# A change to a kernel

A Trainium2 kernel in Tile for eight cores. Each change is traced through the code before it is run; then its result is given, and at the end why.

## The inputs

From the reference program:

~~~python
D_MODEL = 1024
BATCH = 1
SEQ = 512
DEPTH = 2
D_MIX = D_MODEL
W_GROUP = D_MIX // 4
HEAD_DIM = 64
ROT_DIM = HEAD_DIM // 4
ROPE_THETA = 500000.0
Q_BLOCK = 128
EPS = 1e-6
DSA_HEADS = W_GROUP // HEAD_DIM
IDX_HEADS = 8
IDX_DIM = 32
IDX_ROT = IDX_DIM // 4
DSA_TOPK = 256
NSA_HEADS = W_GROUP // HEAD_DIM
CMP_LEN = 32
CMP_STRIDE = 16
SLC_BLOCK = 64
SLC_TOPN = 16
WINDOW = 512
CONV_WIDTH = 3
POOL_GROUPS = 4
POOL_WINDOWS = (2, 4, 8, 16)
POOL_CH = W_GROUP // POOL_GROUPS
D_IN = sum(w for _, w in IN_SPLITS)
kernel_name = "hybrid_parallel_dsa_nsa_conv_pool"
take_rows = jax.vmap(lambda a, i: a[i])
_drawn_inputs = setup_float32
def setup_float32(seed: int = 0) -> dict:
    key = jax.random.key(0)
    ks = jax.random.split(key, 11)
    f32 = jnp.float32
    x = jax.random.normal(ks[0], (BATCH, SEQ, D_MODEL), f32)
    norm_w = 1.0 + 0.1 * jax.random.normal(ks[1], (DEPTH, D_MODEL), f32)
    w_in = jax.random.normal(ks[2], (DEPTH, D_MODEL, D_IN), f32) * D_MODEL ** -0.5
    w_out = jax.random.normal(ks[3], (DEPTH, D_MIX, D_MODEL), f32) * D_MIX ** -0.5
    conv_w = jax.random.normal(ks[4], (DEPTH, CONV_WIDTH, W_GROUP), f32) * CONV_WIDTH ** -0.5
    pe_cmp = 0.02 * jax.random.normal(ks[5], (DEPTH, CMP_LEN, HEAD_DIM), f32)
    w_cmp_k = jax.random.normal(ks[6], (DEPTH, CMP_LEN * HEAD_DIM, HEAD_DIM), f32) * (CMP_LEN * HEAD_DIM) ** -0.5
    w_cmp_v = jax.random.normal(ks[7], (DEPTH, CMP_LEN * HEAD_DIM, HEAD_DIM), f32) * (CMP_LEN * HEAD_DIM) ** -0.5
    pool_w = jax.random.normal(ks[8], (DEPTH, POOL_GROUPS, POOL_CH, POOL_CH), f32) * POOL_CH ** -0.5
    pool_scale = 1.0 + 0.1 * jax.random.normal(ks[9], (DEPTH, W_GROUP), f32)
    final_norm_w = 1.0 + 0.1 * jax.random.normal(ks[10], (D_MODEL,), f32)
    return {"x": x, "norm_w": norm_w, "w_in": w_in, "w_out": w_out, "conv_w": conv_w,
            "pe_cmp": pe_cmp, "w_cmp_k": w_cmp_k, "w_cmp_v": w_cmp_v, "pool_w": pool_w,
            "pool_scale": pool_scale, "final_norm_w": final_norm_w}
def setup_float32(seed=0):
    import zlib
    import numpy as np
    out = dict(_drawn_inputs(seed))
    spreads = {}
    factors = {'pe_cmp': 8.0}
    for name, (base, spread) in spreads.items():
        noise = np.random.default_rng([zlib.crc32(name.encode()), seed]).standard_normal(out[name].shape)
        drawn = base * np.exp(spread * noise) if base else spread * noise
        out[name] = __import__('jax').numpy.asarray(drawn.astype(out[name].dtype))
    for name, factor in factors.items():
        out[name] = (out[name] * factor).astype(out[name].dtype)
    return out
def setup_inputs():
    return {k: jnp.asarray(v).astype(jnp.bfloat16) for k, v in setup_float32(0).items()}
~~~

## The kernel

This version passes the check below. Parts that the changes do not touch are left out, as marked.

~~~python
import ml_dtypes
import numpy as np
import concourse.bass as bass
from concourse.replica_groups import get_cc_xor_peer_info
from concourse import mybir
BF = mybir.dt.bfloat16
F32 = mybir.dt.float32
ALU = mybir.AluOpType
ACT = mybir.ActivationFunctionType
AX = mybir.AxisListType
GROUPS = [list(range(8))]
NEG = -1e30
EPS = 1e-6
DEP = 4
L, D, T = 2, 1024, 512
CMP_N = 31
WINS = (2, 4, 8, 16)
NOSYNC = mybir.DependencyInfo(mybir.DependencyClass.NoSync, mybir.DependencyReason.DATA)
SYNC = mybir.DependencyInfo(mybir.DependencyClass.Sync, mybir.DependencyReason.DATA)
def input_shard_spec():
    return {}
BCOL, FCOL = {}, {}
def _layout(cols, widths):
    off = 0
    for n, w in widths:
        cols[n] = (off, off + w)
        off += w
    return off
NB0 = _layout(BCOL, [("ident", 128), ("ones", 128)])
NB = NB0 + _layout({}, [])
_b = dict(BCOL)
_off = NB0
for _n, _w in (("eq16", 16), ("ind", 4), ("cml", 256), ("et", 64), ("cmpm", 64), ("E", 384), ("perm", 64)):
    BCOL[_n] = (_off, _off + _w)
    _off += _w
NB = _off
NF = _layout(FCOL, [("cs", 48), ("ccos", 32), ("csin", 32), ("winv", 4), ("swap", 128), ("corr", 128), ("pair", 128)])
def _tables():
    q, j = np.meshgrid(np.arange(4), np.arange(16), indexing="ij")
    f32 = np.zeros((8, 128, NF), np.float32)
    b16 = np.zeros((8, 128, NB), np.float32)
    keys = np.arange(512)
    def cs(pos, half):
        inv = 500000.0 ** (-np.arange(half, dtype=np.float32) / np.float32(half))
        ang = pos.astype(np.float32)[:, None] * inv[None, :].astype(np.float32)
        c, s = np.cos(ang), np.sin(ang)
        return np.concatenate([c, c], 1), np.concatenate([-s, s], 1)
    eye = np.eye(128, dtype=np.float32)
    lanes = np.arange(128)
    def put(tab, cols, c, name, off, val, rows=slice(None)):
        a = cols[name][0] + off
        tab[c, rows, a : a + val.shape[-1]] = val
    for c in range(8):
        t = (128 * q + 16 * c + j).reshape(-1)
        c8, s8 = cs(t, 8)
        c4, s4 = cs(t, 4)
        put(f32, FCOL, c, "cs", 0, np.concatenate([c8, s8, c4, s4], 1), slice(0, 64))
        cc, sc = cs(16 * np.arange(32) + 31, 8)
        put(f32, FCOL, c, "ccos", 0, np.concatenate([cc.T, np.ones((48, 32))], 0), slice(0, 64))
        put(f32, FCOL, c, "csin", 0, np.concatenate([sc.T, np.zeros((48, 32))], 0), slice(0, 64))
        perm = np.zeros((64, 64))
        for i in range(16):
            perm[(i + 8) % 16, i] = 1
        put(b16, BCOL, c, "perm", 0, perm, slice(0, 64))
        for ch in range(2):
            lo, hi = WINS[2 * ch], WINS[2 * ch + 1]
            win = np.where(lanes < 64, lo, hi).astype(np.float32)
            put(f32, FCOL, c, "winv", 2 * ch, (1.0 / win)[:, None])
            put(f32, FCOL, c, "winv", 2 * ch + 1, np.where(lanes < 64, 0.0, 1.0 / win)[:, None])
            put(f32, FCOL, c, "corr", 64 * ch, win[:, None] / np.minimum(t[None, :] + 1, win[:, None]))
        put(f32, FCOL, c, "swap", 0, eye[(lanes + 64) % 128])
        put(f32, FCOL, c, "pair", 0, (lanes[:, None] % 64 == lanes[None, :] % 64) / 1024.0)
        put(b16, BCOL, c, "ident", 0, eye)
        put(b16, BCOL, c, "ones", 0, np.full((128, 128), 1.0 / 1024))
        r64 = np.arange(64)
        put(b16, BCOL, c, "eq16", 0, (r64[:, None] % 16 == np.arange(16)[None, :]) / 16.0, slice(0, 64))
        put(b16, BCOL, c, "ind", 0, (r64[:, None] // 16 == np.arange(4)[None, :]) * 1.0, slice(0, 64))
        for half in range(2):
            ks = keys[256 * half : 256 * half + 256]
            put(b16, BCOL, c, "cml", 0, np.where(ks[None, :] <= t[:, None], 0, NEG), slice(64 * half, 64 * half + 64))
        for par in range(2):
            put(b16, BCOL, c, "et", 32 * par, (np.arange(32)[None, :] == lanes[:, None] % 16 + 16 * par) * 1.0)
        for tl in range(2):
            rows = t[32 * tl : 32 * tl + 32]
            n = np.arange(32)
            ok = (16 * n[None, :] + 31 <= rows[:, None]) & (n[None, :] < CMP_N)
            put(b16, BCOL, c, "cmpm", 32 * tl, np.tile(np.where(ok, 0, NEG), (4, 1)))
        for e, (tl, half) in enumerate(((0, 0), (1, 0), (1, 1))):
            base = 64 * half + 32 * tl
            m = np.zeros((128, 128))
            for h in range(4):
                for r in range(32):
                    m[base + r, 32 * h + r] = 1
            put(b16, BCOL, c, "E", 128 * e, m)
    return f32, b16.astype(ml_dtypes.bfloat16)
def bc(ap, axis, n):
    v = ap.unsqueeze(axis)
    shape = list(v.shape)
    shape[axis] = n
    return v.to_broadcast(shape)
class Planner:
    def __init__(self):
        self.events, self.now, self.held, self.freed, self.urgent = {}, 0.0, set(), {}, set()
    def mark(self, name):
        self.events[name] = self.now
    def unlock(self, name):
        self.held.remove(name)
        self.freed[name] = self.now
    def run(self, streams, keep_warm):
        free = {}
        live = [[0.0, rank, g, next(g, None)] for rank, g in enumerate(streams)]
        while True:
            best = None
            for st in live:
# ... lines 115 to 129 left out
                else:
                    start = max(st[0], free.get(want[0], 0.0))
                key = (start - (0.5 if st[1] in self.urgent else 0.0), st[1])
                if best is None or key < best[0]:
                    best = (key, st, start)
# ... lines 135 to 152 left out
def kernel(tc, ins, outs):
    nc = tc.nc
    out = outs[0]
    pid = nc.partition_id()
    tf, tb16 = _tables()
    f32_dram = nc.inline_tensor(tf)
    b16a_dram = nc.inline_tensor(np.ascontiguousarray(tb16[0, :, :NB0]))
    b16b_dram = nc.inline_tensor(np.ascontiguousarray(tb16[:, :, NB0:]))
    with (
        tc.sbuf_pool(name="sb", bufs=1) as sb,
        tc.psum_pool(name="ps", bufs=1) as ps,
    ):
        def S(shape, dt, name, tag=None, bufs=1):
            return sb.tile(shape, dt, name=name, tag=tag or name.split("_")[0], bufs=bufs)
        def P(shape, dt, name, tag, bufs):
            return ps.tile(shape, dt, name=name, tag=tag, bufs=bufs)
        V, A, G, M = nc.vector, nc.scalar, nc.gpsimd, nc.tensor
        dma = nc.sync.dma_start
        A.preload_act_table_set("natural_log_exp_and_others")
        epsc = S([128, 1], F32, "epsc")
# ... lines 173 to 175 left out
        def after(d, *on):
            for o in on:
                tc.add_manual_dep(d.ins, o.ins.name, SYNC, reason="paced load")
        def behind(i, *on):
            for o in on:
                tc.add_manual_dep(i.ins, o.ins.name, NOSYNC, reason="issue order")
            return i
# ... lines 183 to 189 left out
        for l in range(L):
            wi_.append(S([128, 8, 3380], BF, f"win{l}"))
            wo.append(S([128, 8, 1024], BF, f"wo{l}"))
            pw.append(S([128, 2, 128], BF, f"pw{l}"))
            wc.append(S([128, 4, 128], BF, f"wc{l}"))
            G.memset(wc[l][:], 0.0)
        vrow2 = S([16, 128], BF, "vrow2")
# ... lines 197 to 201 left out
        for q in range(4):
            (nc.scalar, nc.sync)[q % 2].dma_start(out=xr[16 * q : 16 * q + 16, :], in_=xv[q, bass.ds(pid, 1)].rearrange("o j d -> (o j) d"))
        A.dma_start(out=vrow2[0:12, :], in_=ins["conv_w"].rearrange("l j (c p) -> (l j c) p", p=128))
        A.dma_start(out=vrow2[12:16, :], in_=ins["pool_scale"].rearrange("l (c p) -> (l c) p", p=128))
        bulk = []
        def load(dst, src, *on):
            d = dma(out=dst, in_=src)
            if len(bulk) >= DEP:
                after(d, bulk[-DEP])
                behind(d, bulk[-1])
            after(d, *on)
            bulk.append(d)
        def load_w(l, a, b, *on):
            st = (4 if b - a > 300 else 8) // (2 if on else 1)
            for k in range(0, 8, st):
                load(wi_[l][:, k : k + st, a:b], wv[l][:, k : k + st, a:b], *on)
        load(wi_[0][:, 4:8, 256:680], wv[0][:, 4:8, 256:680])
        dma(out=b16[:, NB0:NB], in_=b16b_dram[bass.ds(pid, 1)].rearrange("o p f -> (o p) f"))
        f32 = S([128, NF], F32, "f32")
        dma(out=f32[:], in_=f32_dram[bass.ds(pid, 1)].rearrange("o p f -> (o p) f"))
        load_w(0, 1192, 1588)
        load_w(0, 936, 1192)
# ... lines 224 to 230 left out
        def load_cmp(l):
            for hf, nm in enumerate(("w_cmp_k", "w_cmp_v")):
                v = ins[nm][l].rearrange("(a c t d) e -> a c d t e", a=2, c=8, t=2)
                for a in range(2):
                    dma(out=wc[l][64 * hf : 64 * hf + 64, 2 * a : 2 * a + 2, 64 * hf : 64 * hf + 64],
                        in_=v[a, bass.ds(pid, 1)].rearrange("o d t e -> (o d) t e"))
        def B(name, off=0, n=None):
            a, b = BCOL[name]
            return b16[:, a + off : (b if n is None else a + off + n)]
        def F(name, off=0, n=None):
            a, b = FCOL[name]
            return f32[:, a + off : (b if n is None else a + off + n)]
        ident, ones = B("ident"), B("ones")
        E = {(0, 0): B("E", 0, 128), (1, 0): B("E", 128, 128), (1, 1): B("E", 256, 128)}
        cml = B("cml")
        def keep_warm(n, tag="mmB"):
            if n > 0:
                d = P([128, 512], F32, f"warm{len(warmed)}", tag, 2 if tag == "S" else 1)
                warmed.append(d)
                for _ in range(n):
                    M.matmul(d[:, 0:256], lhsT=ident, rhs=b16[:, 0:256], start=True, stop=True)
# ... lines 252 to 265 left out
        def vec_table():
            vps2 = P([128, 16], BF, "vps2", "big", 1)
            M.transpose(vps2[:], vrow2[:], ident[0:16, 0:16])
            V.tensor_copy(vec[:], vps2[:])
        def tap_tables(l):
            cdg[l] = S([128, 6, 128], BF, f"cdg{l}")
            for i in range(6):
                V.tensor_scalar(out=cdg[l][:, i, :], in0=ident, scalar1=vec[:, 6 * l + i : 6 * l + i + 1], scalar2=None, op0=ALU.mult)
        def pe_table():
            pps = P([128, 64], BF, "pps", "big", 1)
            M.transpose(pps[:], perow[:], ident[0:64, 0:64])
            A.copy(peT[:], pps[:])
            G.tensor_copy(pesel[:], peT[:].rearrange("p (a j) -> p a j", j=16)[:, :, bass.ds(2 * pid, 2)])
        def pool_tables(l):
            pwf[l] = S([128, 2, 128], BF, f"pwf{l}")
            pwu[l] = S([128, 2, 128], BF, f"pwu{l}")
            for ch in range(2):
                G.tensor_scalar(out=pwf[l][:, ch, :], in0=pw[l][:, ch, :], scalar1=F("winv", 2 * ch, 1), scalar2=None, op0=ALU.mult)
                G.tensor_scalar(out=pwu[l][:, ch, :], in0=pw[l][:, ch, :], scalar1=F("winv", 2 * ch + 1, 1), scalar2=None, op0=ALU.mult)
        def rope(dst, src, c2, s2, H, half, rows, name, parts=None, eng=None):
            eng = eng or V
            m1 = S([rows, H, 2 * half], F32, f"m1{name}")
            m2 = S([rows, H, 2, half], F32, f"m2{name}")
            eng.tensor_tensor(out=m1[:], in0=src, in1=bc(c2, 1, H), op=ALU.mult)
            for i in range(2):
                eng.tensor_tensor(out=m2[:, :, i, :], in0=src[:, :, half * (1 - i) : half * (1 - i) + half],
                                in1=bc(s2[:, half * i : half * i + half], 1, H), op=ALU.mult)
            m2v = m2[:].rearrange("p h a d -> p h (a d)")
            for d, lo, hi in parts or ((dst, 0, H),):
                i = eng.tensor_tensor(out=d, in0=m1[:, lo:hi], in1=m2v[:, lo:hi], op=ALU.add)
            return i
        def gather(dst, src, pat, tag, **kw):
            with tc.collective(replica_groups=GROUPS, shared_outs=[dst], sems=1, stream=tag) as cc:
                cc.remote_dma_broadcast_einops(dst, src, remote_sem=cc.sems[0], repeat=pat, **kw)
                cc.wait_inc(cc.sems[0], 16, acquire=[dst])
        def sigmoid_tail(dst, e, clamped):
            A.activation(out=e, in_=clamped, func=ACT.Exp)
            A.activation(out=e, in_=e, func=ACT.Ln, bias=1.0)
            A.activation(out=dst, in_=e, func=ACT.Exp, scale=-1.0)
        uall = S([128, 33, 64], BF, "uall")
        G.memset(uall[:], 0.0)
        for l in range(L):
            n_ = lambda s: f"{s}_{l}"
            w = wi_[l]
            last = l == L - 1
            ms_ = tc.manual_schedule(engines={mybir.EngineType.PE, mybir.EngineType.Activation, mybir.EngineType.DVE})
            ms_.__enter__()
            xw = S([128, 8, 64], BF, n_("xw"))
            sq = S([128, 8, 64], BF, n_("sq"))
            xsf = xsrc.rearrange("p k r -> p (k r)")
            for k in (0, 4):
                V.tensor_tensor(out=xw[:, k : k + 4], in0=xsrc[:, k : k + 4], in1=bc(nwT[:, 8 * l + k : 8 * l + k + 4], 2, 64), op=ALU.mult)
            A.activation(out=sq[:], in_=xsrc, func=ACT.Square)
            if l == 0:
                vec_table()
            def proj(t, off, lo, hi, start, stop, ks=range(8)):
                for k in ks:
                    M.matmul(t[:, off : off + hi - lo], lhsT=xw[:, k, :], rhs=w[:, k, lo:hi],
                             start=start and k == 0, stop=stop and k == 7)
# ... lines 325 to 342 left out
            def rcopy(dst, src, s=None):
                A.activation(out=dst, in_=src, func=ACT.Copy, scale=r[:] if s is None else s)
            p1 = P([64, 512], F32, n_("p1"), "mmB", 1)
            def proj1(ks):
                for k in ks:
                    for off, lo, hi in ((0, 1192, 1576), (384, 256, 320), (448, 1576, 1588)):
                        M.matmul(p1[:, off : off + hi - lo], lhsT=xw[:, k, :], rhs=w[:, k, lo:hi],
                                 start=k == 0 and off == 0, stop=k == 7 and off == 448)
# ... lines 351 to 367 left out
            kimine = S([32, 64], BF, n_("kimine"))
            kie = V.tensor_tensor(out=kimine[:], in0=kips[:], in1=rb[0:32], op=ALU.mult)
            kiall = S([32, 8, 64], BF, n_("kiall"))
            gather(kiall[:], kimine[:], "R p f -> S p R f", "i")
# ... lines 372 to 374 left out
            X = S([64, 8, 16], BF, n_("X"))
            V.tensor_tensor(out=X[:], in0=bc(p0[:, 352:360], 2, 16), in1=bc(B("eq16")[0:64], 1, 8), op=ALU.mult)
            V.tensor_scalar(out=csr[:, 0:32], in0=F("cs", 0, 32)[0:64], scalar1=r[:], scalar2=None, op0=ALU.mult)
            qips = P([32, 8, 64], BF, n_("qips"), "big", 1)
            if last:
                proj1(range(2, 5))
            for h in range(8):
                M.transpose(qips[:, h, :], itok[:, h, :], ident[0:64, 0:64])
            qiT = S([32, 4, 8, 16], BF, n_("qiT"))
            V.tensor_copy(qiT[:], qips[:].rearrange("p h (q r) -> p q h r", q=4))
            wps = P([128, 4], F32, n_("wps"), "tp", 1)
            M.matmul(wps[:], lhsT=X[:].rearrange("p h r -> p (h r)"), rhs=B("ind")[0:64], start=True, stop=True)
            wcol = S([128, 4], F32, n_("wcol"))
            V.tensor_copy(wcol[:], wps[:])
            wsel = S([128, 4, 32], BF, n_("wsel"))
            for q in (3, 2, 1):
                wse = G.tensor_scalar(out=wsel[:, q, :], in0=B("et", 32 * (q % 2), 32), scalar1=wcol[:, q : q + 1], scalar2=None, op0=ALU.mult)
            if not last:
                tap_tables(0)
                tap_tables(1)
            proj1(range(5 if last else 0, 8))
            V.tensor_tensor(out=hT[:], in0=xw[:], in1=bc(rb[:], 1, 8), op=ALU.mult)
            scw = P([128, 256], F32, n_("scw"), "oT", 1)
            scp = scw[:]
            for ln in range(0, 128, 32):
                M.matmul(scp[ln : ln + 32, :], lhsT=ident[:, ln : ln + 32], rhs=cml, start=True, stop=ln == 64,
                         tile_position=(0, ln))
            xhi = S([128, 512], BF, n_("xhi"))
            xlo = S([128, 512], BF, n_("xlo")) if last else None
            A.copy(xhi[:], xsf)
            if last:
                xres = S([128, 512], F32, n_("xres"))
                A.copy(xres[:], xsf)
            p2 = P([64, 512], F32, n_("p2"), "mmA", 1)
            ktok = S([64, 384], BF, n_("ktok"))
            G.memset(ktok[:, 192:256], 0.0)
            k3 = p1[:, 128:512].rearrange("p (h d) -> p h d", d=128)
            kt3 = ktok[:, 0:192].rearrange("p (h d) -> p h d", d=64)
            rope(kt3[:, :, 0:16], k3[:, :, 0:16], csr[:, 0:16], csr[:, 16:32], 3, 8, 64, n_("k"))
            def ktok_rest():
                rcopy(kt3[:, :, 16:64], k3[:, :, 16:64])
                rcopy(ktok[:, 256:384], p1[:, 0:128])
            gcl = S([64, 12], F32, n_("gcl"))
            kiq = kiall[:].rearrange("p r (q j) -> p q r j", j=16)
            lgs = {}
            for q in (3, 2, 1):
                nk = 128 * (q + 1)
                lgs[q] = P([128, 512], F32, n_(f"lg{q}"), *(("tp", 1) if q == 1 else ("S", 2)))
                M.matmul(lgs[q][:, 0:nk], lhsT=qiT[:, q].rearrange("p h r -> p (h r)"), rhs=kiq[:, 0 : q + 1], start=True, stop=True)
            for q in (3, 2, 1):
                nk = 128 * (q + 1)
                rl = S([128, 512], BF, n_(f"rl{q}"), "rl", 3)
                if q != 2:
                    A.activation(out=rl[:, 0:nk], in_=lgs[q][:, 0:nk], func=ACT.Relu)
                else:
                    V.tensor_scalar(out=rl[:, 0:nk], in0=lgs[q][:, 0:nk], scalar1=0.0, scalar2=None, op0=ALU.max)
                for half in range(2 if q > 1 else 1):
                    ln = 64 * half + 32 * (q // 2)
                    n = min(nk - 256 * half, 256)
                    M.matmul(scp[ln : ln + 32, 0:n], lhsT=wsel[:, q, :], rhs=rl[:, 256 * half : 256 * half + n],
                             start=False, stop=q == 1 or q == 2, tile_position=(0, ln))
            ktok_rest()
            kps = P([128, 3, 64], BF, n_("kps"), "big", 1)
            for s in range(3):
                M.transpose(kps[:, s, :], ktok[:, 128 * s : 128 * s + 128], ident[0:64, 0:64])
            kmine = S([128, 192], BF, n_("kmine"))
            A.copy(kmine[:], kps[:].rearrange("p s t -> p (s t)"))
            rcopy(vtok[:, 64:192].rearrange("p (s d) -> p s d", d=64), k3[:, 0:2, 64:128])
            A.activation(out=gcl[:], in_=p1[:, 448:460], func=ACT.Copy, scale=r8[:, 1:2])
            G.tensor_scalar(out=gcl[:], in0=gcl[:], scalar1=80.0, scalar2=None, op0=ALU.min)
            if l == 0:
                pe_table()
            kall = S([128, 8, 192], BF, n_("kall"))
            vall = S([128, 4, 192], BF, n_("vall"))
            gather(kall[:], kmine[:], "R p f -> S p R f", "k")
            gather(vall[:], vtok[:], "R (q j) f -> S (R j) q f", "v", sizes={"q": 4})
            if last:
                behind(G.tensor_tensor(out=xlo[:], in0=xres[:], in1=xhi[:], op=ALU.subtract), wse)
            sc = S([128, 256], F32, n_("sc"))
            def keysT(lo, hi, s, nq):
                return kall[lo:hi, :, 64 * s : 64 * s + 64].rearrange("p r (q j) -> p q r j", j=16)[:, 0:nq]
            if last:
                for k in (4, 6):
                    load(wi_[1][:, k : k + 2, 1844:2356], wv[1][:, k : k + 2, 1844:2356], kie)
            for a, b in (((0, 256),) if l == 0 else ()) + ((1844, 2356), (2356, 2868), (2868, 3380), (1588, 1844), (680, 936))[l:]:
                load_w(l, a, b, kie)
                if l == 0 and a in (1844, 680):
                    load_cmp(a == 680)
            def load_out(*on):
                for a in (4, 6, 2, 0):
                    load(wo[l][:, a : a + 2], ins["w_out"][l, 128 * a : 128 * a + 256].rearrange("(k p) n -> p k n", p=128), *on)
            if not last:
                load_out()
            if l == 0:
                for a, b in ((256, 680), (1192, 1588), (936, 1192), (0, 256)):
                    load_w(1, a, b)
                load(wi_[1][:, 0:4, 1844:2356], wv[1][:, 0:4, 1844:2356])
            pool_tables(l)
            if last:
                fnw2 = S([128, 512], BF, "fnw2")
            plan = Planner()
            plan.urgent |= {3, 4}
            mark, unlock = plan.mark, plan.unlock
            at = (dict(q=0.8, kv=6.0, cd1=4.0, cd2=7.8, cd3=11.0, g0=13.0, wo=18.0) if l == 0
                  else dict(q=0.3, kv=4.6, cd1=0.5, cd2=3.6, cd3=8.3, g0=11.6, wo=17.0))
            selb = S([128, 256], BF, n_("selb"))
            def th_sel():
                srt = S([128, 128], F32, n_("srt"))
                sw = S([128, 128], F32, n_("sw"))
                mg = S([128, 128], F32, n_("mg"))
                thr = S([128, 1], F32, n_("thr"))
                CUT = 96
                wk = [S([128, 256], F32, n_("wk0")), S([128, 256], F32, n_("wk1"))]
                cur = scw
                for i in range(16):
                    yield "D", 0.335
                    V.max(out=srt[:, 8 * i : 8 * i + 8], in_=cur[:])
                    if i < 15:
                        yield "D", 0.335
                        V.match_replace(out=wk[i % 2][:], in_to_replace=srt[:, 8 * i : 8 * i + 8], in_values=cur[:], imm_value=-3e38)
                        cur = wk[i % 2]
                    if 8 * i + 8 == CUT:
                        for lo in (0, 64):
                            yield "P", 0.3
                            G.tensor_copy(sw[lo : lo + 64, 0:CUT], srt[64 - lo : 128 - lo, 0:CUT])
                    if i == 14:
                        yield "D", 0.2
                        V.tensor_tensor(out=mg[:, 128 - CUT : CUT], in0=srt[:, 128 - CUT : CUT], in1=sw[:, 128 - CUT : CUT][:, ::-1], op=ALU.max)
                    if i == 0:
                        yield "A", 0.3
                        A.copy(sc[:], scw[:])
                        mark("scw")
                for lo in (0, 64):
                    yield "D", 0.08
                    V.tensor_copy(sw[lo : lo + 64, CUT:128], srt[64 - lo : 128 - lo, CUT:128])
                yield "D", 0.1
                V.tensor_tensor(out=mg[:, CUT:128], in0=srt[:, CUT:128], in1=sw[:, 0 : 128 - CUT][:, ::-1], op=ALU.max)
                yield "D", 0.1
                V.tensor_tensor(out=mg[:, 0 : 128 - CUT], in0=srt[:, 0 : 128 - CUT], in1=sw[:, CUT:128][:, ::-1], op=ALU.max)
                yield "D", 0.2
                V.tensor_reduce(out=thr[:], in_=mg[:], axis=AX.X, op=ALU.min)
                yield "D", 0.26
                V.tensor_scalar(out=selb[:], in0=sc[:], scalar1=thr[:], scalar2=NEG, op0=ALU.is_lt, op1=ALU.mult)
                mark("selb")
            qaT = S([64, 2, 4, 32], BF, n_("qaT"))
            qbT = S([128, 2, 4, 32], BF, n_("qbT"))
            gcol = S([128, 2, 3], F32, n_("gcol"))
            def th_q():
                plan.held.add("mmA")
                q8 = p2[:].rearrange("p (h d) -> p h d", d=64)
                qq = S([64, 8, 64], BF, n_("qq"))
                qrot = S([64, 8, 16], F32, n_("qrot"))
                yield "at", at["q"]
                yield "PE", 1.2
                proj(p2, 256, 936, 1192, True, False)
                yield "PE", 1.2
                proj(p2, 0, 0, 256, False, True)
                yield "A", 0.22
                rcopy(qrot[:], q8[:, :, 0:16], r8[:, 0:1])
                yield "A", 0.45
                rcopy(qq[:, :, 16:64], q8[:, :, 16:64], r8[:, 0:1])
                unlock("mmA")
                yield "P", 1.5
                rope(qq[:, :, 0:16], qrot[:], F("cs", 0, 16)[0:64], F("cs", 16, 16)[0:64], 8, 8, 64, n_("q"), eng=G)
                yield "lock", "tp"
                yield "PE", 0.6
                qps = P([128, 8, 64], BF, n_("qps"), "tp", 1)
                for h in range(8):
                    for half in range(2 if h >= 4 else 1):
                        M.transpose(qps[64 * half : 64 * half + 64, h, :], qq[:, h, :], ident[0:64, 0:64])
                yield "A", 0.26
                A.copy(qbT[:], qps[:, 4:8].rearrange("p h (t r) -> p t h r", t=2))
                mark("qb")
                gsg = S([64, 12], BF, n_("gsg"))
                ge = S([64, 12], F32, n_("ge"))
                yield "A", 0.3
                sigmoid_tail(gsg[:], ge[:], gcl[:])
                yield "A", 0.26
                A.copy(qaT[:], qps[0:64, 0:4].rearrange("p h (t r) -> p t h r", t=2))
                mark("qa")
                unlock("tp")
                yield "lock", "tp"
                yield "PE", 0.2
                gps = P([128, 2, 3], F32, n_("gps"), "tp", 1)
                for t in range(2):
                    for h in range(4):
                        M.matmul(gps[32 * h : 32 * h + 32, t, :], lhsT=ident[0:64, 32 * t : 32 * t + 32],
                                 rhs=gsg[:, 3 * h : 3 * h + 3], start=True, stop=True)
                yield "A", 0.06
                A.copy(gcol[:], gps[:])
                mark("gcol")
                unlock("tp")
            kcT = S([64, 32], BF, n_("kcT"))
            vct = S([32, 64], BF, n_("vct"))
            def th_cmp():
                yield "at", at["kv"]
                kk = S([128, 2, 2, 32], BF, n_("kk"))
                kn = kall[:, :, 128:192].rearrange("p r (q j) -> p j q r", j=16)
                for a in range(2):
                    yield "P", 0.42
                    for t in range(2):
                        G.tensor_tensor(out=kk[:, a, t].rearrange("p (q r) -> p q r", r=8),
                                        in0=kn[:, bass.ds(2 * pid + t, 1)].rearrange("p o q r -> p (o q) r"),
                                        in1=pesel[:, 2 * l + a, t : t + 1].unsqueeze(2).to_broadcast([128, 4, 8]), op=ALU.add)
                yield "lock", "oT"
# ... lines 580 to 607 left out
                yield "P", 0.2
                G.tensor_tensor(out=km[:, 0, :], in0=cT[0:64, :], in1=F("ccos")[0:64], op=ALU.mult)
                yield "D", 0.1
                V.tensor_tensor(out=km[:, 1, :], in0=kr, in1=F("csin")[0:64], op=ALU.mult)
                yield "P", 0.2
                G.tensor_tensor(out=kcT[:], in0=km[:, 0, :], in1=km[:, 1, :], op=ALU.add)
# ... lines 614 to 618 left out
            def projT(dst, i, c0, first, fin):
                for k in range(8):
                    M.matmul(dst[:, i, :], lhsT=w[:, k, c0 : c0 + 128], rhs=hT[:, k, :], start=first and k == 0, stop=fin and k == 7)
# ... lines 622 to 624 left out
            def th_gates(part, cols, when):
# ... lines 626 to 646 left out
                yield "P", 0.6
                G.tensor_tensor(out=sg[:, s4], in0=gt[:, s4], in1=gx[:, s4], op=ALU.mult)
                mark("sg%d" % part)
            mixC = S([128, 2, 64], BF, n_("mixC"))
            mixD = S([128, 2, 64], BF, n_("mixD"))
            def th_cd():
# ... lines 653 to 669 left out
                for ch in range(2):
                    yield "P", 0.28
                    G.tensor_tensor(out=uv[:, ch], in0=qj(ccx[:, 0:2])[:, ch], in1=qj(ccx[:, 2:4])[:, ch], op=ALU.mult)
                    yield "P", 0.18
                    ue = G.tensor_copy(uv[:, 2 + ch], qj(ccx[:, 4:6])[:, ch])
# ... lines 675 to 687 left out
                yield "A", 0.3
                A.copy(ext[:, :, :, 0:16], uh[:, bass.ds(pid, 1)].rearrange("p o s q j -> p (o s) q j"))
                yield "lock", "tp"
                pd = P([128, 6, 64], F32, n_("pd"), "tp", 1)
                mm = []
                for ch in range(2):
                    for j in range(3):
                        mm.append((ch, cdg[l][:, 2 * j + ch, :], ext[:, ch, :, 14 + j : 30 + j]))
                    for s in range(WINS[2 * ch + 1]):
                        lw = pwf[l] if s < WINS[2 * ch] else pwu[l]
                        mm.append((2 + ch, lw[:, ch, :], ext[:, 2 + ch, :, 16 - s : 32 - s]))
                    mm.append((4 + ch, pw[l][:, ch, :], ext[:, 2 + ch, :, 16:32]))
                for i, (o, lt, rh) in enumerate(mm):
                    if i % 14 == 0:
# ... lines 702 to 706 left out
                yield "P", 0.4
                G.tensor_tensor(out=t1[:], in0=ccx[:, 6:8], in1=sg[:, 4:6], op=ALU.mult)
                yield "D", 0.2
                V.tensor_tensor(out=mixC[:], in0=pd[:, 0:2], in1=t1[:], op=ALU.mult)
                mark("mixC")
                yield "D", 0.2
                V.tensor_tensor(out=t2[:], in0=pd[:, 2:4], in1=F("corr").rearrange("p (c r) -> p c r", c=2), op=ALU.mult)
                yield "D", 0.2
                V.tensor_tensor(out=t2[:], in0=t2[:], in1=pd[:, 4:6], op=ALU.subtract)
                for ch in range(2):
                    yield "D", 0.13
                    V.scalar_tensor_tensor(out=mixD[:, ch, :], in0=t2[:, ch, :], scalar=vec[:, 12 + 2 * l + ch : 13 + 2 * l + ch],
                                           in1=sg[:, 6 + ch, :], op0=ALU.mult, op1=ALU.mult)
                mark("mixD")
                unlock("tp")
            def causal(t, mr):
                return [(256 * h, 256, E[(t, h)], mr) for h in range(t + 1)]
            def branch(nm, t, lhsT, rhs, nk, masks, gate, v, acc, late=None):
# ... lines 725 to 736 left out
                V.tensor_reduce(out=nb[:], in_=sp[:, 0:nk], axis=AX.X, op=ALU.max, negate=True)
                pr = S([128, nk], BF, n_(f"pr{nm}"), "pra" if late else "pr", 2)
                sm = S([128, 1], F32, n_(f"sm{nm}"))
                yield "A", 0.25 + 0.41 * nk / 512
                A.activation(out=pr[:], in_=sp[:, 0:nk], func=ACT.Exp, bias=nb[:], accum_out=sm[:])
                mark("exp" + nm)
                rc = S([128, 1], F32, n_(f"rc{nm}"))
# ... lines 744 to 746 left out
                if late:
                    yield "D", 0.16
                    V.tensor_scalar(out=dg[:], in0=ident, scalar1=rc[:], scalar2=None, op0=ALU.mult)
                else:
                    yield "on", "gcol"
                    yield "P", 0.42
                    G.tensor_scalar(out=dg[:], in0=ident, scalar1=rc[:], scalar2=gate, op0=ALU.mult, op1=ALU.mult)
                nch = nk // 128
                yield "lock", "mmA"
                pt = P([128, 4, 128], F32, n_(f"pt{nm}"), "mmA", 1)
                yield "PE", 0.1 * nch
                for c in range(nch):
                    M.matmul(pt[:, c, :], lhsT=pr[:, 128 * c : 128 * c + 128], rhs=dg[:], start=True, stop=True)
                pb = S([128, nch, 128], BF, n_(f"pb{nm}"), "pb", 2)
                yield "A", 0.05 + 0.43 * nch / 4
# ... lines 762 to 770 left out
                else:
                    yield from bankB()
                yield "PE", 0.1 * nch
                for c in range(nch):
                    pv_into(acc, v(c), pb[:, c, :], t)
            def pv_into(acc, v, pb, t):
                acc[1] += 1
                pv = pb.rearrange("k (a b r) -> k a b r", a=2, b=2)
                for par in range(2):
                    M.matmul(acc[0][64 * par : 64 * par + 64, :, 32 * t : 32 * t + 32], lhsT=v, rhs=pv[:, :, par, :],
                             start=acc[1] == 1, stop=acc[1] == acc[2])
                if acc[1] == acc[2]:
                    mark(acc[3])
            def bankB():
                if accB[0] is None:
                    accB[0] = "asked"
                    yield "lock", "oT"
                    accB[0] = P([128, 2, 64], F32, n_("oB"), "oT", 1)
                    mark("oBbank")
                yield "on", "oBbank"
            def th_c():
# ... lines 792 to 806 left out
                unlock("tp")
                pr = S([128, 2, 32], BF, n_("prc"))
                yield "A", 0.2
                A.activation(out=pr[:], in_=sh[:], func=ACT.Exp)
                sm = S([128, 2], F32, n_("smc"))
                yield "D", 0.1
                V.tensor_reduce(out=sm[:], in_=pr[:], axis=AX.X, op=ALU.add)
                yield "D", 0.07
                V.tensor_scalar(out=sm[:], in0=sm[:], scalar1=1e-30, scalar2=None, op0=ALU.max)
# ... lines 816 to 819 left out
                for t in range(2):
                    yield "P", 0.42
                    G.tensor_scalar(out=dg[:, t], in0=ident, scalar1=sm[:, t : t + 1], scalar2=gcol[:, t, 0:1], op0=ALU.mult, op1=ALU.mult)
                yield "lock", "mmA"
                pt = P([32, 2, 128], F32, n_("ptc"), "mmA", 1)
                yield "PE", 0.2
                for t in range(2):
                    M.matmul(pt[:, t, :], lhsT=pr[:, t, :], rhs=dg[:, t], start=True, stop=True)
                pb = S([32, 2, 128], BF, n_("pbc"))
                yield "A", 0.26
                A.copy(pb[:], pt[:])
                unlock("mmA")
                yield from bankB()
                yield "PE", 0.2
                for t in range(2):
                    pv_into(accB, vct[:], pb[:, t, :], t)
            mixA = S([128, 2, 64], BF, n_("mixA"))
            mixB = S([128, 2, 64], BF, n_("mixB"))
            accB, accA = [None, 0, 14, "oB"], [None, 0, 6, "oA"]
            qs = lambda b, t: qbT[b : b + 64, t]
            slc = lambda t: branch(f"s{t}", t, qs(0, t), keysT(0, 64, 0, 2 * t + 2), 256 * (t + 1), causal(t, cml), gcol[:, t, 1:2],
                                   lambda c: vall[:, c, 64:128], accB)
            win = lambda t: branch(f"w{t}", t, qs(64, t), keysT(64, 128, 0, 2 * t + 2), 256 * (t + 1), causal(t, cml), gcol[:, t, 2:3],
                                   lambda c: vall[:, c, 128:192], accB)
            dsa = lambda t: branch(f"a{t}", t, qaT[:, t], keysT(0, 64, 1, 2 * t + 2), 256 * (t + 1), causal(t, cml), None,
                                   lambda c: vall[:, c, 0:64], accA, late=causal(t, selb[:]))
            def th_lane(first):
                yield "at", at["kv"]
                yield "on", "qb"
                yield from first(0)
                yield from first(1)
            def th_dsa(t):
                yield "on", "exp%s1" % "sw"[t]
                yield "on", "qa"
                yield from dsa(t)
            def th_mixB():
                yield "on", "oB"
                yield "on", "sg0"
                yield "D", 0.2
                V.tensor_tensor(out=mixB[:], in0=accB[0][:], in1=sg[:, 0:2], op=ALU.mult)
                mark("mixB")
            xob = [None]
            def oproj(c, mix, fin):
                if last:
                    for h in range(2):
                        M.matmul(xob[0][64 * h : 64 * h + 64, :], lhsT=mix, rhs=wo[l][:, c, 512 * h : 512 * h + 512],
                                 start=False, stop=fin, tile_position=(0, 64 * h))
                else:
                    for d in range(8):
                        M.matmul(xob[0][:, 64 * d : 64 * d + 64], lhsT=wo[l][:, c, 128 * d : 128 * d + 128], rhs=mix,
                                 start=False, stop=fin and d == 7)
            def th_out():
                xob[0] = P([128, 512], F32, n_("xo"), "xo", 1)
                yield "PE", 0.6
                if last:
                    for i, part in enumerate((xhi, xlo)):
                        for k in range(8):
                            h = k // 4
                            M.matmul(xob[0][64 * h : 64 * h + 64, 128 * (k % 4) : 128 * (k % 4) + 128], lhsT=part[:, 64 * k : 64 * k + 64],
                                     rhs=ident, start=i == 0 and k % 4 == 0, stop=False, tile_position=(0, 64 * h))
                else:
                    M.matmul(xob[0][:], lhsT=ident, rhs=xhi[:], start=True, stop=False)
                mark("xo")
            def th_part(need, cs, mix):
                yield "at", at["wo"]
                yield "on", "xo"
                yield "on", need
                for c in cs:
                    yield "PE", 0.26
                    oproj(c, mix[:, c % 2, :], False)
                mark("o" + need)
            def th_last():
                yield "on", "oA"
                yield "on", "sg0"
                yield "D", 0.2
                V.tensor_tensor(out=mixA[:], in0=accA[0][:], in1=sg[:, 2:4], op=ALU.mult)
                for need in ("mixC", "mixD", "mixB"):
                    yield "on", "o" + need
                yield "PE", 0.5
                for c in range(2):
                    oproj(c, mixA[:, c, :], c == 1)
            plan.run([th_sel(), th_q(), th_cmp(), th_dsa(0), th_dsa(1), th_lane(slc), th_lane(win), th_c(), th_cd(), th_gates(1, [2612, 2740, 3124, 3252], "cd3"), th_gates(0, [1588, 1716, 680, 808], "g0"), th_mixB(), th_out(), th_part("mixC", (4, 5), mixC), th_part("mixD", (6, 7), mixD), th_part("mixB", (2, 3), mixB), th_last()], keep_warm)
            ms_.__exit__(None, None, None)
            xo = xob[0]
            xsrc = xo[:].rearrange("p (k r) -> p k r", k=8)
        sqf = S([128, 512], BF, "sqf", "sq")
        ss = S([128, 1], F32, "ss")
        A.activation(out=sqf[:], in_=xo[:], func=ACT.Square, accum_out=ss[:])
        msf = P([128, 1], F32, "msf", "tp", 1)
        M.matmul(msf[:], lhsT=F("pair"), rhs=ss[:], start=True, stop=True)
        rf = S([128, 1], F32, "rf")
        A.activation(out=rf[:], in_=msf[:], func=ACT.Ln, bias=epsc[:])
        A.activation(out=rf[:], in_=rf[:], func=ACT.Exp, scale=-0.5)
        xf = S([128, 512], F32, "xf", "xres")
        V.tensor_tensor(out=xf[:], in0=xo[:], in1=fnw2[:], op=ALU.mult)
        ov = out.rearrange("b (q r j) (h f) -> h q j (b r) f", q=4, r=8, h=2)
        yall = S([128, 8, 512], BF, "yall", "win0")
        ys = []
        for i in range(2):
            ys.append(S([128, 256], BF, f"y{i}", "pr", 2))
            V.tensor_scalar(out=ys[i][:], in0=xf[:, 256 * i : 256 * i + 256], scalar1=rf[:], scalar2=None, op0=ALU.mult)
        with tc.collective(replica_groups=GROUPS, shared_outs=[yall[:]], sems=1, stream="y") as cc:
            for arm in tc.SwitchCoreId([mybir.EngineType.Pool, mybir.EngineType.SP, mybir.EngineType.Activation], n=128):
                rank = arm.logical % 8
                to = get_cc_xor_peer_info(arm.logical, rank, node_id_4=arm.node_id_4)
                for i in range(2):
                    cc.remote_dma(yall[:, rank, 256 * i : 256 * i + 256], ys[i][:], remote_sem=cc.sems[0],
                                  pid=to.peer_pid, routing_id=to.peer_routing_id, dma_engine_mask=to.peer_dma_mask)
                if rank == 0:
                    peers = [get_cc_xor_peer_info(arm.logical + s, s, node_id_4=arm.node_id_4) for s in range(8)]
                    cc.wait_inc(cc.sems[0], 2 * sum(p.peer_dma_mask.bit_count() for p in peers), acquire=[yall[:]])
                    for h in range(2):
                        for q in range(4):
                            (nc.sync, nc.scalar)[q % 2].dma_start(out=ov[h, q], in_=yall[64 * h + 16 * q : 64 * h + 16 * q + 16])
~~~

## The check

Each version is built for the chip and then run in the instruction-level simulator with its race detector on. The run must end, and the outputs must be finite and agree with the reference within bounds. A version can fail by a data race, a semaphore race, a deadlock, NaN or inf, wrong values, a read of memory that it has not written, or a refusal by the build. The simulator fills memory that was never written with NaN and refuses most reads of bytes that still belong to an earlier tile. Tile gives a tile its slot at its first write; tiles of one tag take their slots in the order in which the code first writes them, while other ready work may be reordered; a deadlock over slots is found when the kernel is built.

## Change 1, to the kernel above

~~~diff
--- before.py
+++ after.py
@@ -1,7 +1,6 @@
 import ml_dtypes
 import numpy as np
 import concourse.bass as bass
-from concourse.replica_groups import get_cc_xor_peer_info
 from concourse import mybir
 BF = mybir.dt.bfloat16
 F32 = mybir.dt.float32
@@ -473,7 +472,7 @@
             if last:
                 fnw2 = S([128, 512], BF, "fnw2")
             plan = Planner()
-            plan.urgent |= {3, 4}
+            plan.urgent |= {3, 4, 7}
             mark, unlock = plan.mark, plan.unlock
             at = (dict(q=0.8, kv=6.0, cd1=4.0, cd2=7.8, cd3=11.0, g0=13.0, wo=18.0) if l == 0
                   else dict(q=0.3, kv=4.6, cd1=0.5, cd2=3.6, cd3=8.3, g0=11.6, wo=17.0))
@@ -912,22 +911,15 @@
         A.activation(out=rf[:], in_=rf[:], func=ACT.Exp, scale=-0.5)
         xf = S([128, 512], F32, "xf", "xres")
         V.tensor_tensor(out=xf[:], in0=xo[:], in1=fnw2[:], op=ALU.mult)
-        ov = out.rearrange("b (q r j) (h f) -> h q j (b r) f", q=4, r=8, h=2)
-        yall = S([128, 8, 512], BF, "yall", "win0")
-        ys = []
+        ov = out.rearrange("b (q p) (h i f) -> i h p (b q) f", q=4, h=2, i=2)
+        yall = S([128, 2, 4, 2, 256], BF, "yall", "win0")
         for i in range(2):
-            ys.append(S([128, 256], BF, f"y{i}", "pr", 2))
-            V.tensor_scalar(out=ys[i][:], in0=xf[:, 256 * i : 256 * i + 256], scalar1=rf[:], scalar2=None, op0=ALU.mult)
-        with tc.collective(replica_groups=GROUPS, shared_outs=[yall[:]], sems=1, stream="y") as cc:
-            for arm in tc.SwitchCoreId([mybir.EngineType.Pool, mybir.EngineType.SP, mybir.EngineType.Activation], n=128):
-                rank = arm.logical % 8
-                to = get_cc_xor_peer_info(arm.logical, rank, node_id_4=arm.node_id_4)
-                for i in range(2):
-                    cc.remote_dma(yall[:, rank, 256 * i : 256 * i + 256], ys[i][:], remote_sem=cc.sems[0],
-                                  pid=to.peer_pid, routing_id=to.peer_routing_id, dma_engine_mask=to.peer_dma_mask)
-                if rank == 0:
-                    peers = [get_cc_xor_peer_info(arm.logical + s, s, node_id_4=arm.node_id_4) for s in range(8)]
-                    cc.wait_inc(cc.sems[0], 2 * sum(p.peer_dma_mask.bit_count() for p in peers), acquire=[yall[:]])
-                    for h in range(2):
-                        for q in range(4):
-                            (nc.sync, nc.scalar)[q % 2].dma_start(out=ov[h, q], in_=yall[64 * h + 16 * q : 64 * h + 16 * q + 16])
+            y = S([128, 256], BF, f"y{i}", "pr", 2)
+            V.tensor_scalar(out=y[:], in0=xf[:, 256 * i : 256 * i + 256], scalar1=rf[:], scalar2=None, op0=ALU.mult)
+            with tc.collective(replica_groups=GROUPS, shared_outs=[yall[:, i]], sems=1, stream=f"y{i}") as cc:
+                for h in range(2):
+                    cc.remote_dma_broadcast_einops(yall[:, i, :, h, :], y[64 * h : 64 * h + 64, :], remote_sem=cc.sems[0],
+                                                   repeat="R (q j) f -> S (R j) q f", sizes={"q": 4})
+                cc.wait_inc(cc.sems[0], 32, acquire=[yall[:, i]])
+            for h in range(2):
+                (nc.sync, nc.scalar)[h].dma_start(out=ov[i, h], in_=yall[:, i, :, h, :])
~~~

### Trace

1. The diff, hunk by hunk.
 - The import of `get_cc_xor_peer_info` goes.
 - `plan.urgent` gains index 7: the choice of next stream in `Planner.run`, hence issue order on PE, Activation and DVE, and possibly use of banks tagged "tp", "mmA", "oT".
 - `ov` is a new view of `out`; `yall` becomes [128, 2, 4, 2, 256] under tag "win0".
 - The list `ys` becomes `y`, two tiles of tag "pr", bufs 2.
 - One collective with stream "y", a `SwitchCoreId` and per-rank `remote_dma` becomes two collectives, streams "y0" and "y1", each with two broadcasts and a wait for 32.
 - Eight output DMAs on rank 0 become four on every core.

2. Import. The only printed uses of `get_cc_xor_peer_info` are `to = ...` and `peers = ...`, both inside the removed block. No printed name dangles.

3. Which stream is 7? In the `plan.run` list: 0 `th_sel`, 1 `th_q`, 2 `th_cmp`, 3 and 4 `th_dsa`, 5 and 6 the lanes, 7 `th_c`. The key is `start - (0.5 if st[1] in self.urgent else 0.0)`, so `th_c` wins ties within half a microsecond. Its values still depend on Tile's tracked dependencies; only the order alters.

4. Could the new order break the accumulation in bank "oB"? `accB = [None, 0, 14, "oB"]`. Contributions: slc 2 + 4, win 2 + 4, `th_c` 2, total 14. `pv_into` counts in the order of issue, so `start` and `stop` follow whoever is first and last. Suppose `th_c` is first: t=0 issues par 0 on partitions 0–63 and par 1 on 64–127, both with `start=True`. The Trainium skill's PSUM page says that such a write clears the bits over the bank in the written quadrants, so par 0 clears quadrants 0–1 and par 1 clears 2–3. At t=1, columns 32–63 of each a have clear bits and are overwritten, as wanted; later matmuls add. A middle count such as 7 has neither flag, and count 14 sets `stop` and marks "oB". Sound in any order.

5. Could the new order deadlock over locks? In the printed part, `th_c` does `unlock("tp")`, later locks "mmA", issues its matmuls, copies, does `unlock("mmA")`, and only then enters `bankB`. It holds nothing while asking for "oT". In `bankB` one stream sets "asked" and the rest wait on "oBbank". The "oT" holder in `th_cmp` has left-out lines, as have the head of `th_c` and parts of `branch` and `run`; they are not guessed at. Nothing printed makes a circular wait, and the bias merely reorders ready choices.

6. The slot of `yall`. Bytes per partition: 2·4·2·256·2 = 8192; before, 8·512·2 = 8192. The tag "win0" is sized by `wi_[0]`, 8·3380·2 = 54080 bytes. No growth. Could a peer write there while this core still reads layer 0 weights? `shared_outs=[yall[:, i]]` declares the destination to the collective, whose ready signal its peers wait for, and Tile orders the slot's first write after the release of `win0`. That is the same declaration route for both halves, and the weights' readers lie in layer 0.

7. Index mapping. A token is t = 128q + 16c + j, and row in `xo` is 16q + j, in half h at partition 64h + row. Column 256i + f of half h is model column 512h + 256i + f. The pattern "R (q j) f -> S (R j) q f" with q=4 takes `y[64 * h : 64 * h + 64, :]` (64 × 256, j=16) to partition 16R + j, slot q, column f. Destination `yall[:, i, :, h, :]` is 128 × 4 × 256: 8·16 = 128 agrees. First trip i=0, h=0, R=0, j=0, q=0 goes to partition 0. Middle: i=0, h=1, R=3, j=5, q=2 goes to partition 53, slot 2, which must be token 256+48+5 = 309 = 128·2 + 53. Last: i=1, h=1, R=7, j=15, q=3 goes to partition 127, token 511, columns 768–1023.

8. Output view. "b (q p) (h i f) -> i h p (b q) f" gives p = 128, f = 256, and token 128q + p, column 512h + 256i + f. `ov[i, h]` is 128 × 4 × 256, the shape of its source. Values land right. Four DMAs cover all (i, h), so every element of `out` is written once per core; each core holds the full gathered result.

9. Semaphore count. In `gather`, one broadcast over eight ranks is met by `wait_inc(cc.sems[0], 16, ...)`. Here two broadcasts per collective raise one semaphore, so the sum is 32, and the wait is for 32. Could a partial count pass? 32 needs both complete; the DMA page warns only against intermediate values. Each i has its own collective with its own `cc.sems[0]`, so second-half arrivals cannot feed the first wait.

10. Reads and reuse. `y0` and `y1` take the two "pr" slots, 512 bytes each, within the 1024 of a 512-key `pr`. Each is written fully by V from `xf` before its broadcasts. Output DMAs for i=0 read `yall[:, 0]` while remote writes to `yall[:, 1]` may arrive: bytes 0–4095 against 4096–8191 of each partition, disjoint. The acquire of `yall[:, i]` orders the DMAs after arrival. Source partitions starting at 64 are an ordinary dim-0 slice for a DMA. The removed wait belonged to the removed sends, so none is orphaned.

11. Weighing. No fault stands. The riskiest new access is the output DMA reading `yall[:, i, :, h, :]`, written by eight cores; `cc.wait_inc(cc.sems[0], 32, acquire=[yall[:, i]])` closes it. Residual doubt lies in the unseen planner lines under the new priority and in one more collective stream. The forecast is a pass.

Verdict before the run: it passes the check (chance of passing: 83 in 100).

### Result

The version passed the check.

## Why change 1 passed

A near version read memory that it had not written, or went out of bounds:

~~~text
concourse.bass_interp.WorkerFailure: Worker process crashed during simulation: 3 (exit code 1), 4 (exit code 1), 6 (exit code 1), 7 (exit code 1), 8 (exit code 1)
Worker 3 raised RuntimeError: Attempt to read data for sbuf tensor yall_1867 (id: 260) accessed memory that's potentially conflicting with
- win0_118 (line 166, id: 11)
(The other workers' errors are in this exception's `raised`, and on stderr.)
~~~

From that version to this one (the hunks that bear on the fault; 2 others are left out):

~~~diff
--- before.py
+++ after.py
@@ -913,21 +912,14 @@
         xf = S([128, 512], F32, "xf", "xres")
         V.tensor_tensor(out=xf[:], in0=xo[:], in1=fnw2[:], op=ALU.mult)
-        ov = out.rearrange("b (q r j) (h f) -> h q j (b r) f", q=4, r=8, h=2)
-        yall = S([128, 8, 512], BF, "yall", "win0")
-        ys = []
+        ov = out.rearrange("b (q p) (h i f) -> i h p (b q) f", q=4, h=2, i=2)
+        yall = S([128, 2, 4, 2, 256], BF, "yall", "win0")
         for i in range(2):
-            ys.append(S([128, 256], BF, f"y{i}", "pr", 2))
-            V.tensor_scalar(out=ys[i][:], in0=xf[:, 256 * i : 256 * i + 256], scalar1=rf[:], scalar2=None, op0=ALU.mult)
-        with tc.collective(replica_groups=GROUPS, shared_outs=[yall[:]], sems=1, stream="y") as cc:
-            for arm in tc.SwitchCoreId([mybir.EngineType.Pool], n=128):
-                rank = arm.logical % 8
-                to = get_cc_xor_peer_info(arm.logical, rank, node_id_4=arm.node_id_4)
-                for i in range(2):
-                    cc.remote_dma(yall[:, rank, 256 * i : 256 * i + 256], ys[i][:], remote_sem=cc.sems[0],
-                                  pid=to.peer_pid, routing_id=to.peer_routing_id, dma_engine_mask=to.peer_dma_mask)
-                if rank == 0:
-                    peers = [get_cc_xor_peer_info(arm.logical + s, s, node_id_4=arm.node_id_4) for s in range(8)]
-                    cc.wait_inc(cc.sems[0], 2 * sum(p.peer_dma_mask.bit_count() for p in peers), acquire=[yall[:]])
-        for h in range(2):
-            for q in range(4):
-                (nc.sync, nc.scalar)[q % 2].dma_start(out=ov[h, q], in_=yall[64 * h + 16 * q : 64 * h + 16 * q + 16])
+            y = S([128, 256], BF, f"y{i}", "pr", 2)
+            V.tensor_scalar(out=y[:], in0=xf[:, 256 * i : 256 * i + 256], scalar1=rf[:], scalar2=None, op0=ALU.mult)
+            with tc.collective(replica_groups=GROUPS, shared_outs=[yall[:, i]], sems=1, stream=f"y{i}") as cc:
+                for h in range(2):
+                    cc.remote_dma_broadcast_einops(yall[:, i, :, h, :], y[64 * h : 64 * h + 64, :], remote_sem=cc.sems[0],
+                                                   repeat="R (q j) f -> S (R j) q f", sizes={"q": 4})
+                cc.wait_inc(cc.sems[0], 32, acquire=[yall[:, i]])
+            for h in range(2):
+                (nc.sync, nc.scalar)[h].dma_start(out=ov[i, h], in_=yall[:, i, :, h, :])
~~~

The easiest place to break is the read of `yall` by the output DMAs, which run on every core. Tag "win0" means those bytes still belong to the layer 0 weights until something writes `yall` on that core.

In the near version every core's `cc.remote_dma` targeted rank 0, and only the `rank == 0` arm announced a count. The loop with `out=ov[h, q]` stood after the switch, outside `if rank == 0:`, so all cores read `yall` although only rank 0's copy was filled. The join pads the other arms' counts, so nothing there waits for data. The message fits: worker 3 read `yall_1867` while it conflicted with `win0_118`. Five workers are listed; rank 0, whose copy was filled, would account for one of the three absent, and the message does not explain the other two. The kernel before the change was protected because its output DMAs stood inside `if rank == 0:`.

Here `cc.remote_dma_broadcast_einops(...)` pushes each core's halves into every core's `yall`. Each sender adds 2 per broadcast, so 8 senders and 2 broadcasts give 32, as `cc.wait_inc(cc.sems[0], 32, acquire=[yall[:, i]])` declares, and the later DMA reads wait for that. The deciding rule, that the simulator refuses most reads of bytes still belonging to an earlier tile, these output DMAs' reads among them, comes from the check and the message.

The trace in hindsight. Step 8 with step 9 decided it: "each core holds the full gathered result", and 2 × 16 = 32 is met by the wait. Step 11 named the right access and line. Recounted and right: 54080 and 8192 bytes, tokens 309 and 511, 14 contributions to "oB", 512-byte `y` tiles in 1024-byte slots.

One slip, step 3: "so `th_c` wins ties within half a microsecond" does not hold against streams 3 and 4, which are in `urgent` too and win an equal key by lower index.

Step 5 rested in part on the left-out lines of `run`, `branch`, `th_c` and `th_cmp`, and said so; the pass settles its deadlock doubt for this build. The pass settles nothing about a chip (not run).

To carry over. When a gather to one rank and the output DMAs that read it are rewritten, check that every core executing the read also receives all the bytes, under a count that its read acquires.
